# A change to a kernel

A Trainium2 kernel in raw Bass. Each change is traced through the code before it is run; then its result is given, and at the end why.

## The inputs

From the reference program:

~~~python
D_MODEL = 1024
BATCH = 1
SEQ = 1024
DEPTH = 1
DEC_BATCH = 8
DEC_SEQ = 8
PAST_LEN = 4096
PAGE_SIZE = 128
N_META = 16
N_HEADS = 8
QK_NOPE = 64
QK_ROPE = 32
QK_HEAD = QK_NOPE + QK_ROPE
V_HEAD = D_MODEL // N_HEADS
Q_LORA = 3 * D_MODEL // 8
KV_LORA = D_MODEL // 4
POOL_WIDTH = D_MODEL // 2
POOL_WINDOWS = (2, 4, 8, 16)
POOL_GROUPS = len(POOL_WINDOWS)
POOL_GROUP_WIDTH = POOL_WIDTH // POOL_GROUPS
POOL_GROUP_OUT = D_MODEL // POOL_GROUPS
POOL_STATE = max(POOL_WINDOWS) - 1
D_FF = 4 * D_MODEL
ROPE_BASE = 10000.0
EPS = 1e-6
Q_BLOCK = 128
SCALE = QK_HEAD ** -0.5
IN_WIDTHS = (POOL_WIDTH, Q_LORA, KV_LORA, QK_ROPE, 2 * D_MODEL)
D_IN = sum(IN_WIDTHS)
IN_SPLITS = tuple(int(s) for s in np.cumsum(IN_WIDTHS)[:-1])
kernel_name = "hybrid_pool_mla_decoder_step"
_drawn_inputs = setup_inputs
def setup_inputs(seed: int = 0) -> dict:
    key = jax.random.key(seed)
    ks = jax.random.split(key, 26)
    n_pages = PAST_LEN // PAGE_SIZE
    n_used = DEC_BATCH * n_pages
    n_phys = n_used + n_used // 4
    f32 = jnp.float32
    def nrm(k, shape, scale):
        return jax.random.normal(k, shape, f32) * scale
    def gain(k, n):
        return 1.0 + 0.1 * jax.random.normal(k, (n,), f32)
    page_table = jax.random.permutation(ks[5], n_phys)[:n_used].reshape(DEC_BATCH, n_pages).astype(jnp.int32)
    return {
        "x_prompt": nrm(ks[0], (BATCH, SEQ, D_MODEL), 1.0),
        "x_sample": nrm(ks[1], (DEC_BATCH, DEC_SEQ, D_MODEL), 1.0),
        "cache_kv_latent": nrm(ks[2], (n_phys, PAGE_SIZE, KV_LORA), 1.0),
        "cache_k_rope": nrm(ks[3], (n_phys, PAGE_SIZE, QK_ROPE), 1.0),
        "state_pool": nrm(ks[4], (DEC_BATCH, POOL_STATE, POOL_WIDTH), 1.0),
        "page_table": page_table,
        "meta_tokens": nrm(ks[6], (N_META, D_MODEL), 1.0),
        "g_attn": gain(ks[7], D_MODEL),
        "w_in": nrm(ks[8], (D_MODEL, D_IN), D_MODEL ** -0.5),
        "g_q_lat": gain(ks[9], Q_LORA),
        "w_uq": nrm(ks[10], (Q_LORA, N_HEADS * QK_HEAD), Q_LORA ** -0.5),
        "g_kv_lat": gain(ks[11], KV_LORA),
        "g_qn_nope": gain(ks[12], QK_NOPE),
        "g_qn_rope": gain(ks[13], QK_ROPE // 2),
        "w_uk": nrm(ks[14], (KV_LORA, N_HEADS, QK_NOPE), KV_LORA ** -0.5),
        "g_kn_nope": gain(ks[15], QK_NOPE),
        "g_kn_rope": gain(ks[16], QK_ROPE // 2),
        "w_uv": nrm(ks[17], (KV_LORA, N_HEADS, V_HEAD), KV_LORA ** -0.5),
        "w_pool_map": nrm(ks[18], (POOL_GROUPS, POOL_GROUP_WIDTH, POOL_GROUP_OUT), POOL_GROUP_WIDTH ** -0.5),
        "pool_scale": gain(ks[19], D_MODEL),
        "w_o": nrm(ks[20], (D_MODEL, D_MODEL), D_MODEL ** -0.5),
        "g_mlp": gain(ks[21], D_MODEL),
        "w_ff1": nrm(ks[22], (D_MODEL, D_FF), D_MODEL ** -0.5),
        "w_ff2": nrm(ks[23], (D_FF, D_MODEL), D_FF ** -0.5),
    }
def setup_inputs(seed=0):
    import zlib
    import numpy as np
    out = dict(_drawn_inputs(seed))
    spreads = {}
    factors = {'cache_kv_latent': 4.093,
     'cache_k_rope': 7.526,
     'g_q_lat': 8.0,
     'g_qn_nope': 8.0,
     'g_qn_rope': 8.0,
     'g_kn_nope': 8.0,
     'g_kn_rope': 8.0}
    for name, (base, spread) in spreads.items():
        noise = np.random.default_rng([zlib.crc32(name.encode()), seed]).standard_normal(out[name].shape)
        drawn = base * np.exp(spread * noise) if base else spread * noise
        out[name] = __import__('jax').numpy.asarray(drawn.astype(out[name].dtype))
    for name, factor in factors.items():
        out[name] = (out[name] * factor).astype(out[name].dtype)
    return out
~~~

## The kernel

This version passes the check below. Parts that the changes do not touch are left out, as marked.

~~~python
from contextlib import ExitStack
import numpy as np
import concourse.bass as bass
from concourse import mybir
from concourse.alu_op_type import AluOpType as ALU
ACT = mybir.ActivationFunctionType
F32 = mybir.dt.float32
F32R = mybir.dt.float32r
I32 = mybir.dt.int32
AX = mybir.AxisListType
RMAX = bass.bass_isa.ReduceOp.max
P = 128
D = 1024
KD = D // P
# ... lines 15 to 28 left out
VH = 128
# ... lines 30 to 33 left out
GP = 4
# ... lines 35 to 71 left out
def three_pass(nc, out, lh, ll, rh, rl, first, last):
    nc.tensor.matmul(out, lh, rh, start=first, stop=False)
    nc.tensor.matmul(out, lh, rl, start=False, stop=False)
    return nc.tensor.matmul(out, ll, rh, start=False, stop=last)
def f32(ap):
    return ap.bitcast(F32)
def gate_chunks():
    cols = [P * g for g in range(4)]
    for j in range(KD):
        cols += [POOL + LAT + P * j, POOL + LAT + D + P * j]
    return cols
# ... lines 83 to 119 left out
def load_values(nc, A, T, E, p):
    cols = A["w_uv"].rearrange("(k p) h d -> p k (h d)", p=P)[:, :, 2 * VH * p:2 * VH * (p + 1)]
    nc.sync.dma_start(T["w_raw"][:], cols).then_inc(E["w_in"], 16)
def front(nc, A, C, ps, tiles, xh, xl, cTh, cTl, Q, G, y, block, T, E):
# ... lines 124 to 128 left out
    cols = gate_chunks()
    NCH = len(cols)
    with ExitStack() as ctx:
# ... lines 132 to 139 left out
        xn = early("fr_xn", [P, D])
        hsq = early("fr_hsq", [P, 2 * H * QK])
        x = early("fr_x", [P, 2, D])
# ... lines 143 to 195 left out
        def _(sp):
# ... lines 197 to 211 left out
            for c in range(2):
                sp.wait_ge(s["xnd"], N - (N - 1 + c) % 2)
                sp.dma_start(raw[:, c], w_all[:, :, cols[c]:cols[c] + P]).then_inc(mw_in[c], 16)
# ... lines 215 to 220 left out
            for c in range(2, NCH):
                sp.wait_ge(M["wl"], c - 1)
                sp.dma_start(raw[:, c % 2], w_all[:, :, cols[c]:cols[c] + P]).then_inc(mw_in[c % 2], 16)
# ... lines 224 to 235 left out
        def _(pool):
            pool.dma_start(C["g_attn"][:], row(A["g_attn"]).broadcast_to([P, D])).then_inc(gain_in, 16)
# ... lines 238 to 280 left out
        def _(act):
            def copy_qk(i):
                r, par = tiles[i][1], i % 2
# ... lines 284 to 289 left out
                for half in range(2):
                    nc.scalar.activation(qk[0:r, par, 0, 4 * half:4 * half + 4, :],
                                         ps[0:r, 4 + half, 0:4 * QK].rearrange("p (h d) -> p h d", d=QK),
                                         ACT.Copy).then_inc(s["qkc"], 1)
                nc.scalar.activation(qk[0:r, par, 1, :, 0:NOPE], ps[0:r, 6, :].rearrange("p (h d) -> p h d", d=NOPE),
                                     ACT.Copy).then_inc(s["qkc"], 1)
            def square_x(i):
# ... lines 297 to 299 left out
                nc.scalar.activation(junk[0:r, 0:D], x[0:r, i % 2, :], ACT.Square,
# ... lines 301 to 303 left out
            def square_qk(i):
                r, par = tiles[i][1], i % 2
# ... lines 306 to 308 left out
                nc.scalar.activation(hsq[0:r, :], qk[0:r, par].rearrange("p a h d -> p (a h d)"),
# ... lines 310 to 312 left out
            def copy_lat(i):
                r, bank = tiles[i][1], lat_bank(i)
                act.wait_ge(s["latp"], i + 1)
                wait_past(act, s["ropek"], i)
                nc.scalar.activation(lat[0:r, 0:QL], ps[0:r, bank, 0:QL], ACT.Copy).then_inc(s["latc"], 1)
                nc.scalar.activation(lat[0:r, QL:LAT], ps[0:r, bank + 1, 0:LAT - QL], ACT.Copy).then_inc(s["latc"], 1)
# ... lines 319 to 452 left out
        def _(dve):
# ... lines 454 to 463 left out
            def window(u, t, lo, out, g, shape):
                src, w, n = u, 1, shape
                cut = (lambda ap, a, b: ap[:, a:b]) if len(u.shape) == 2 else (lambda ap, a, b: ap[:, :, a:b])
                for s in range(g + 1):
                    dst = t[s % 2]
                    link(nc.vector.tensor_tensor(cut(dst, 2 * w - 1, n), cut(src, 2 * w - 1, n), cut(src, w - 1, n - w),
                                                 ALU.add))
# ... lines 471 to 473 left out
            def mean_x(i):
                r = tiles[i][1]
                dve.wait_ge(s["ssx"], i + 1)
                nc.vector.tensor_scalar(st[0:r, i, 1:2], st[0:r, i, 0:1], 1.0 / D, EPS, ALU.mult, ALU.add).then_inc(s["vx"], 1)
            def rotate(i):
                r, tt, par = tiles[i][1], tiles[i][2], i % 2
                cos, sin = rope_of(tt, r)
                dve.wait_ge(s["qkc"], 3 * i + 2)
                q_rope = qk[0:r, par, 0, :, NOPE:QK]
# ... lines 483 to 489 left out
                nc.vector.tensor_tensor(q_rope, rt[0:r, 0], rt[0:r, 1], ALU.add).then_inc(s["roped"], 1)
                nc.vector.tensor_copy(qk[0:r, par, 1, :, NOPE:QK], b32(ckr[0:r, i % 2, KV:KV + ROPE], ROPE)).then_inc(s["roped"], 1)
# ... lines 492 to 501 left out
            def scale_qk(i):
                r, par = tiles[i][1], i % 2
                S = lambda a, b: st[0:r, i, a:b]
                dve.wait_ge(s["sq"], i + 1)
                nc.vector.tensor_reduce(S(16, 32), hsq[0:r, :].rearrange("p (h d) -> p h d", d=QK), AX.X,
                                        ALU.add).then_inc(s["ssh"], 1)
                dve.wait_ge(s["ssh"], i + 1)
                nc.vector.tensor_scalar(S(32, 48), S(16, 32), 1.0 / QK, EPS, ALU.mult, ALU.add).then_inc(s["vh"], 1)
# ... lines 510 to 512 left out
                allh = qk[0:r, par].rearrange("p a h d -> p (a h) d")
                nc.vector.tensor_tensor(allh, allh, S(64, 80).unsqueeze(2).broadcast_to([r, 2 * H, QK]),
                                        ALU.mult).then_inc(s["norm"], 1)
            def mean_lat(i):
                r = tiles[i][1]
                dve.wait_ge(s["ss2"], 2 * i + 2)
                nc.vector.tensor_scalar(st[0:r, i, 5:6], st[0:r, i, 3:4], 1.0 / QL, EPS, ALU.mult, ALU.add).then_inc(s["v2"], 1)
                nc.vector.tensor_scalar(st[0:r, i, 6:7], st[0:r, i, 4:5], 1.0 / KV, EPS, ALU.mult, ALU.add).then_inc(s["v2"], 1)
# ... lines 521 to 529 left out
            def scale_lat(i):
# ... lines 531 to 549 left out
                nc.vector.tensor_tensor(ckr[0:r, i % 2, KV:KV + ROPE], krt[0:r, 0, :], krt[0:r, 1, :],
                                        ALU.add).then_inc(s["ropek"], 1)
# ... lines 552 to 649 left out
        def _(pe):
            def turn_heads(i, half):
# ... lines 652 to 655 left out
                for a, bank, done, read in ((0, 0, "qtp", "qtc"), (1, 1, "ktp", "ktc")):
                    wait_past(pe, s[read], 2 * i + half)
                    for h in range(4 * half, 4 * half + 4):
                        last = nc.tensor.transpose(ps[0:QK, bank, (h % 4) * P:(h % 4) * P + r],
# ... lines 660 to 671 left out
            def latent(i, k, part):
                r, x0 = tiles[i][1], tiles[i][3]
                a, b = ((0, QL), (QL, LAT))[part]
                return three_pass(nc, ps[0:r, lat_bank(i) + part, 0:b - a], xh[:, k, x0:x0 + r], xl[:, k, x0:x0 + r],
# ... lines 676 to 687 left out
            def queries_and_keys(i):
# ... lines 689 to 701 left out
                for k in range(2):
                    last = three_pass(nc, ps[0:r, 6, :], cTh[:, k, c0:c0 + r], cTl[:, k, c0:c0 + r],
# ... lines 704 to 806 left out
def prompt_attention(nc, A, C, ps, cTh, cTl, Q, G, m, B, arrived, c_rows, block, T, E):
    NK = TP // P + 1
    QC = 512
    NT = QC // P
# ... lines 811 to 856 left out
    last_in = lambda bank, n: max(i for i in range(n) if bank_of[i] == bank)
    for n in range(N):
        free = [5, 6] if any(m - 2 <= n <= m + 1 for m in long_tiles.values()) else [4, 5, 6]
        bank_of.append(min(free, key=lambda bank: last_in(bank, n) if bank in bank_of else -1))
    with ExitStack() as ctx:
# ... lines 862 to 870 left out
        S = {k: sem("pa_" + k) for k in ("mask", "padded", "scores", "max", "exp", "rden", "scaled", "t", "hi", "lo", "pv", "out", "m")}
# ... lines 872 to 874 left out
        def row_of(t):
            tile, at = next(home for home in prob if t in home[1])
            a = sum(wide[at[0]:t])
# ... lines 878 to 993 left out
        def _(dve):
# ... lines 995 to 1003 left out
            def gate(j):
# ... lines 1005 to 1013 left out
                nc.vector.tensor_tensor(mixed[:, u % 2], mixed[:, u % 2], gm[:, u % 2, 0], ALU.add).then_inc(S["m"], 1)
            for n in range(N + 3):
                if n >= N:
                    gate(n - 3)
                    continue
# ... lines 1019 to 1043 left out
        def _(pe):
            def score(s):
                u, t = s // NT, tile_of(s)
                h, _qc = units[u]
                tile = slice(P * t, P * (t + 1))
# ... lines 1049 to 1057 left out
                for a, b, at in chunks_of(t):
                    from_ = max(a, seen[t] - P)
                    last = three_pass(nc, flat[:, at:at + b - a], qh[h % 2][:, tile], ql[h % 2][:, tile], kh[h % 2][:, a:b],
                                      kl[h % 2][:, a:b], True, from_ >= b)
                    if from_ < b:
                        c = from_ - (seen[t] - P)
                        last = nc.tensor.matmul(flat[:, at + from_ - a:at + b - a], late_r[:], ident_r[:, c:c + b - from_],
                                                start=False, stop=True)
                last.then_inc(S["scores"], 1)
            def product(j):
# ... lines 1068 to 1074 left out
                vcols = slice((h % 2) * VH, (h % 2 + 1) * VH)
                last = three_pass(nc, ps[:, 7, a:b], vh[0:r, (h // 2) % 2, kt, vcols], vl[0:r, (h // 2) % 2, kt, vcols],
# ... lines 1077 to 1080 left out
            for n in range(N + 3):
                if n < N:
# ... lines 1083 to 1087 left out
                    bank = bank_of[n]
                    if bank in bank_of[:n]:
                        pe.wait_ge(S["lo"], last_in(bank, n) + 1)
                    over = [s for s in long_tiles if long_tiles[s] <= n]
                    if bank == 4 and over:
                        pe.wait_ge(S["exp"], max(over) + 1)
                    if kind == "value":
                        if n == first_value[p]:
                            pe.wait_ge(S["w_lo"], p + 1)
                        r = slice(TS + P * i, TS + P * i + keys_of[i])
                        for rc in range(2):
                            last = three_pass(nc, ps[0:keys_of[i], bank, 0:2 * VH], cTh[:, rc, r], cTl[:, rc, r],
                                              w_h[p % 2][:, rc, :], w_l[p % 2][:, rc, :], rc == 0, rc == 1)
                    else:
# ... lines 1102 to 1106 left out
                        for t in range(max(NT * qc, i - 1), NT * qc + NT):
                            last = nc.tensor.transpose(ps[0:keys_of[i], bank, P * (t % NT):P * (t % NT) + P],
# ... lines 1109 to 1166 left out
    sp = nc.sync
# ... lines 1168 to 1180 left out
def sample_attention(nc, A, C, ps, B, arrived, block):
    HQ = H * NNEW
    HALF = H // 2 * NOPE
    NP = 4
    parts = [slice(2 * GP * i, 2 * GP * (i + 1)) for i in range(NP)]
    with ExitStack() as ctx:
# ... lines 1187 to 1197 left out
        S = {k: sem("sa_" + k) for k in (
            "transposed", "hi", "lo", "krt", "krhi", "krlo", "q", "kn", "sq", "ssq", "rope", "ropec", "summed", "krsq", "krss",
            "var", "sd", "rinv", "scaled", "most", "newcopied", "pair", "lmax", "turned", "top", "spread", "gmax",
            "shifted", "exp", "prob_hi", "prob_lo", "const", "c_hi", "c_lo", "ctx", "ctx_copied", "folded", "rden", "ctxn", "mask0", "mask1", "mask", "zeros", "ones", "uk_hi", "uk_lo",
            "ukt", "ukt_c", "qr_hi", "qr_lo", "qt", "qt_hi", "qt_lo", "new", "s_new", "first", "second", "apart", "lower", "scaled_first", "joined")}
# ... lines 1203 to 1224 left out
        def pe_step(pe, g, valid):
# ... lines 1226 to 1246 left out
            def page(j):
# ... lines 1248 to 1254 left out
                keys = slice(j * P, (j + 1) * P)
                a, b = ps[:, kn_bank(j), 0:HALF + HQ], ps[:, kn_bank(j) + 1, 0:HALF]
                for rc in range(2):
                    hi, lo = cTh[:, p1, rc, keys], cTl[:, p1, rc, keys]
                    wa, wb = B["wq"][:, x // GS % 2, rc], B["w_late"][:, rc]
                    three_pass(nc, a, hi, lo, wa[:, 0, :], wa[:, 1, :], rc == 0, rc == 1)
                    last = three_pass(nc, b, hi, lo, wb[:, 0, :], wb[:, 1, :], rc == 0, rc == 1)
# ... lines 1262 to 1300 left out
            if valid(0):
# ... lines 1302 to 1304 left out
                hi, lo = (qrz[:, (b * 2 + part) * GP * HQ:(b * 2 + part + 1) * GP * HQ] for part in range(2))
                three_pass(nc, ps[:, 2, P:P + GP * HQ], krTh[:, g % 2, :], krTl[:, g % 2, :], hi, lo, True, True
# ... lines 1307 to 1321 left out
        def first_half(pe, t0, t1):
            for t in range(t0, t1):
                if t in (0, parts[1].start):
# ... lines 1325 to 1329 left out
        def act_step(act, g, valid):
# ... lines 1331 to 1338 left out
            def exponential(i):
# ... lines 1340 to 1342 left out
                piece = prob[:, b % 2, slice(parts[i].start, parts[i].stop + (i == NP - 1)), :]
# ... lines 1344 to 1384 left out
        def shift(eng, op, e, b, pieces):
# ... lines 1386 to 1388 left out
            for i in pieces:
                span = slice(parts[i].start, parts[i].stop + (i == NP - 1))
# ... lines 1391 to 1393 left out
        def dve_step(dve, g, valid):
            p1 = (g - 1) % 2
            def probabilities(j):
                if last_of(g, 5):
                    b = (g - 5) // GS
                    dve.wait_ge(S["prob_hi"], b * NP + j + 1)
                    nc.vector.tensor_tensor(prob_hl[:, parts[j], 1, :], prob[:, b % 2, parts[j], :], f32(prob_hl[:, parts[j], 0, :]),
                                            ALU.subtract).then_inc(S["prob_lo"], 1)
            def scores_and_norms(j):
# ... lines 1403 to 1409 left out
                nc.vector.tensor_tensor(summed[:, p1, j * HQ:(j + 1) * HQ], ps[:, kn_bank(j), HALF:HALF + HQ],
                                        rope[:, p1, j * HQ:(j + 1) * HQ], ALU.add).then_inc(S["summed"], 1)
                nc.vector.tensor_reduce(ss[:, p1, j * H:(j + 1) * H], sq[:, j % 2, :].rearrange("p (h d) -> p h d", d=NOPE),
                                        AX.X, ALU.add).then_inc(S["ssq"], 1)
# ... lines 1414 to 1480 left out
            if valid(1):
                dve.wait_ge(S["krsq"], g)
                nc.vector.tensor_reduce(krss[:, p1, :], krsq[:, p1, :, :], AX.X, ALU.add).then_inc(S["krss"], 1)
                dve.wait_ge(S["krss"], g)
                dve.wait_ge(S["ssq"], 4 * g)
                nc.vector.tensor_tensor(var[:, p1, :].rearrange("p (t h) -> p t h", h=H),
                                        ss[:, p1, :].rearrange("p (t h) -> p t h", h=H),
                                        krss[:, p1, :].unsqueeze(2).broadcast_to([P, GP, H]), ALU.add).then_inc(S["var"], 1)
        def pool_step(pool, g, valid):
            if last_of(g, 5):
# ... lines 1491 to 1493 left out
                for i in range(NP):
                    pool.wait_ge(S["exp"], b * NP + i + 1)
                    nc.gpsimd.tensor_tensor(turn[:, i:i + 1], eps[0:1, :], eps[0:1, :], ALU.mult)
                    nc.gpsimd.tensor_copy(prob_hl[:, parts[i], 0, :], prob[:, b % 2, parts[i], :]).then_inc(S["prob_hi"], 1)
# ... lines 1498 to 1526 left out
        qt_view = lambda part, rc: B["qt"][:, :, rc, part, :].rearrange("p b (h q) -> p b h q", h=H)
        keys_of = lambda part: ((B["wq"][:, 0, :, part, 0:HALF], w_uk[:, :, 0:HALF]), (B["wq"][:, 1, :, part, 0:HALF], w_uk[:, :, 0:HALF]),
                                (B["w_late"][:, :, part, :], w_uk[:, :, HALF:2 * HALF]))
        qrz_of = lambda j, part: B["qrz"][ROPE * j:ROPE * (j + 1), :, part, j, :].rearrange("p b (h q) -> p b h q", h=H)
        qr_of = lambda j: qr[ROPE * j:ROPE * (j + 1)].rearrange("p h (b q) -> p b h q", b=NSEQ)
        @block.tensor
        def _(pe):
# ... lines 1534 to 1553 left out
            for t in range(NPAGE // 2, NPAGE):
                if t in (parts[NP // 2].start, parts[NP - 1].start):
# ... lines 1556 to 1577 left out
        def _(dve):
# ... lines 1579 to 1582 left out
            nc.vector.tensor_tensor(B["fold"][:], C["ident"][:, 0:HQ], C["ident"][:, HQ:P], ALU.add)
# ... lines 1584 to 1600 left out
            nc.vector.tensor_tensor(B["s_new"][0:TS].rearrange("p b (h q) -> p b h q", h=H), per_seq(ps[0:TS, 7, :]),
                                    mask[:].unsqueeze(2).broadcast_to([TS, NSEQ, H, NNEW]), ALU.add).then_inc(S["s_new"], 1)
# ... lines 1603 to 1620 left out
def tail(nc, A, C, ps, room, B, m_rows, G, x_tiles, results, block, SA):
    NF = FF // FB
    NGR = 3
    LAP = 2 * NGR
    NS = NF * NGR
    NT = 9
# ... lines 1627 to 1631 left out
    with ExitStack() as ctx:
# ... lines 1633 to 1643 left out
        h8 = sb("h8", [P, D])
# ... lines 1645 to 1649 left out
        raw2 = sb("f_raw2", [P, 2, D])
        xn0 = room[:, 0:D]
# ... lines 1652 to 1657 left out
        w2h = late_h[:, 0:2 * D].rearrange("p (a n) -> p a n", a=2)
        w2l = late_l[:, 0:2 * D].rearrange("p (a n) -> p a n", a=2)
        zh = late_h[:, 2 * D:2 * D + 4 * 384].rearrange("p (b a n) -> p b a n", b=2, a=2)
        zl = late_l[:, 2 * D:2 * D + 4 * 384].rearrange("p (b a n) -> p b a n", b=2, a=2)
        z = room[:, D:D + 2 * 384].rearrange("p (a n) -> p a n", a=2)
        junk = raw2[:, 0, :]
        xn = [xn0, raw2[:, 1, :]]
        h07 = m
        h = [h07[:, t, :] for t in range(8)] + [h8[:]]
        gain = C["g_attn"]
        ctxT = h8[:].rearrange("p (c b h q) -> p c b h q", c=2, b=NSEQ, h=H)
        gs = gain[:].rearrange("p (w h n) -> p w h n", w=2, h=H)
        uv_in, gates_in = sem("sv_uv"), sem("sv_gates")
        in_o = [sem(f"o_w{i}") for i in range(4)]
        m_in = [sem(f"o_m{t}") for t in range(KD)]
        x_in = [sem(f"o_x{t}") for t in range(NT)]
        g_in = sem("o_gain")
        in1, in2, stored = sem("f_in1"), sem("f_in2"), sem("f_stored")
        folded = sem("f_folded")
        S = {k: sem("f_" + k) for k in ("ctx_turned", "ctx_copied", "values", "gated", "m8", "mh8", "ml8", "mh", "ml", "woh", "wol", "p", "h", "h8z", "ss", "var", "sd", "r", "xn", "tp", "hi",
                                        "lo", "w1h", "w1l", "w2h", "w2l", "p1", "relu", "z", "zh", "side", "zl", "p2", "y")}
        w_o = A["w_o"].rearrange("(k p) n -> p k n", p=P)
        w1 = A["w_ff1"].rearrange("(k p) f -> p k f", p=P)
        w2 = A["w_ff2"].rearrange("(c p) n -> p c n", p=P)
        @block.sync
        def _(sp):
            def load_m(k):
                sp.dma_start(m[:, k, :], m_rows[k]).then_inc(m_in[k], 16)
            def load_o(i):
                half, k = i // KD, i % KD
                if i >= 4:
                    sp.wait_ge(S["wol"], i - 3)
                sp.dma_start(o_raw[:, i % 4, :], w_o[:, k, 512 * half:512 * half + 512]).then_inc(in_o[i % 4], 16)
            sp.wait_ge(SA["ctx"], NG - 12)
            sp.dma_start(raw2[:], A["w_uv"].rearrange("(k p) h d -> p k (h d)", p=P)).then_inc(uv_in, 16)
            sp.wait_ge(SA["rope"], NG)
            for i in range(3):
                load_o(i)
            sp.wait_ge(SA["ctx"], NG - GS)
            for k in range(4):
                load_m(k)
            sp.wait_ge(SA["newcopied"], NSEQ)
            sp.wait_ge(SA["lmax"], NSEQ + 1)
            load_o(3)
            sp.wait_ge(SA["scaled"], NG)
            for w in range(2):
                sp.dma_start(gs[:, w], G[:, :, w, SEQ:TOK].rearrange("j p n -> p j n")).then_inc(gates_in, 16)
            for k in (4, 5):
                load_m(k)
            load_o(4)
            sp.wait_ge(SA["second"], 1)
            load_m(6)
            load_o(5)
            load_m(7)
            load_o(6)
            load_o(7)
            for i in range(KD, 2 * KD):
                load_o(i)
                if i == KD:
                    sp.wait_ge(S["m8"], 1)
                    sp.dma_start(gain[:], row(A["g_mlp"]).broadcast_to([P, D])).then_inc(g_in, 16)
            sp.wait_ge(S["wol"], 2 * KD)
            sp.dma_start(raw1[:], w1[:, :, 0:FB]).then_inc(in1, 16)
            sp.wait_ge(S["ss"], NT)
            sp.wait_ge(S["tp"], 2 * (NT - 1))
            sp.dma_start(raw2[:], w2[:, 0:2, :]).then_inc(in2, 16)
            with sp.Fori(1, NF) as fb:
                sp.wait_ge(S["w1l"], fb)
                sp.dma_start(raw1[:], w1[:, :, bass.ds(fb * FB, FB)]).then_inc(in1, 16)
                sp.wait_ge(S["w2l"], fb)
                sp.dma_start(raw2[:], w2[:, bass.ds(fb * 2, 2), :]).then_inc(in2, 16)
            y_p, y_s = results
            for n in range(NGR - 1):
                sp.wait_ge(S["y"], 6 * (NS - NGR) + 6 * (n + 1))
                sp.dma_start(y_p[:, 3 * n:3 * n + 3, :], h07[:, 3 * n:3 * n + 3, :]).then_inc(stored, 16)
            last = 6 * (NS - 1)
            sp.wait_ge(folded, 2)
            sp.dma_start(y_s, h8[0:TS, :]).then_inc(stored, 16)
            sp.wait_ge(S["y"], last + 4)
            sp.dma_start(y_p[:, 6, :], h07[:, 6, :]).then_inc(stored, 16)
# ... lines 1738 to 1745 stand in the diff
                pool.wait_ge(S["ml"], t + 1)
                pool.dma_start(h[t], x_tiles[t]).then_inc(x_in[t], 16)
            pool.wait_ge(S["values"], 1)
            nc.gpsimd.memset(h8[TS:P, :], 0.0).then_inc(S["h8z"], 1)
            pool.dma_start(h8[0:TS, :], x_tiles[8]).then_inc(x_in[8], 16)
        def steps(emit, eng):
            for t in range(LAP):
                emit(eng, t, t, 0, lambda x, t=t: 0 <= t - x, True)
            with eng.Fori(1, NS // LAP) as lap:
                for k in range(LAP):
                    emit(eng, k, lap * LAP + k, lap, lambda x: True, True)
            for t in range(NS, NS + 3):
                emit(eng, t % LAP, t, t // LAP, lambda x, t=t: t - x < NS, False)
        def side_count(lap, k, a):
            return 4 * lap + (2 * ((k - 2) // NGR) + a + 1)
        def square(t):
            r = tiles[t][1]
            nc.scalar.wait_ge(S["h"], NT + t + 1)
            nc.scalar.activation(junk[0:r, :], h[t][0:r, :], ACT.Square, accum_out=st[0:r, t, 0:1]).then_inc(S["ss"], 1)
            nc.scalar.wait_ge(S["var"], t + 1)
            nc.scalar.activation(st[0:r, t, 2:3], st[0:r, t, 1:2], ACT.Sqrt).then_inc(S["sd"], 1)
        def turned(t, half):
            bank = 6 if t == NT - 1 else 2 * (t % 2)
            return ps[:, bank + half, :].rearrange("p (a b) -> p a b", b=P)[:, :, 0:tiles[t][1]]
        def columns(x, t, half):
            return x[:, 4 * half:4 * half + 4, P * t:P * t + tiles[t][1]]
        def high(t):
            for half in range(2):
                nc.scalar.wait_ge(S["tp"], 2 * t + half + 1)
                nc.scalar.activation(columns(mh, t, half), turned(t, half), ACT.Copy).then_inc(S["hi"], 1)
        def low(t):
            for half in range(2):
                nc.vector.wait_ge(S["hi"], 2 * t + half + 1)
                nc.vector.tensor_tensor(columns(ml, t, half), turned(t, half), f32(columns(mh, t, half)),
                                        ALU.subtract).then_inc(S["lo"], 1)
        def transpose_tile(pe, t):
            r = tiles[t][1]
            pe.wait_ge(S["xn"], t + 1)
            if 2 <= t < NT - 1:
                pe.wait_ge(S["lo"], 2 * (t - 1))
            for k in range(KD):
                last = nc.tensor.transpose(turned(t, k // 4)[:, k % 4, :], xn[t % 2][0:r, k * P:(k + 1) * P],
                                           C["ident"][0:r, 0:r])
                if k % 4 == 3:
                    last.then_inc(S["tp"], 1)
        def pe_step(pe, k, t, lap, valid, more):
            if valid(2):
                n, par, wp = (k - 2) % NGR, k % 2, ((k - 2) % LAP) // NGR
                fb = lap * 2 + (k - 2) // NGR
                pe.wait_ge(S["w1l"], fb + 1)
                if not valid(5):
                    pe.wait_ge(S["lo"], (14, 16, 18)[n])
                c0, w = groups[n][0], width[n]
                for a in range(2):
                    if valid(4):
                        pe.wait_ge(S["relu"], 2 * t + (a - 7))
                    for kk in range(KD):
                        last = three_pass(nc, ps[:, 2 * par + a, 0:w], w1h[:, wp, kk, a * P:(a + 1) * P],
                                          w1l[:, wp, kk, a * P:(a + 1) * P], mh[:, kk, c0:c0 + w], ml[:, kk, c0:c0 + w],
                                          kk == 0, kk == KD - 1)
                    last.then_inc(S["p1"], 1)
                    if not valid(3) and a == 0:
                        transpose_tile(pe, NT - 1)
            if valid(3):
                n, par, wp = (k - 3) % NGR, (k + 1) % 2, ((k - 3) % LAP) // NGR
                fb = lap * 2 + (k - 3) // NGR
                pe.wait_ge(S["w2l"], fb + 1)
                pe.wait_ge(S["zl"], 2 * t - 4)
                for i, (tile, half) in enumerate(pieces[n]):
                    bank = 4 + (6 * ((k - 3) % LAP) + i) % 4
                    if valid(4) or i >= 4:
                        pe.wait_ge(S["y"], 6 * t + (i - 21))
                    elif i == 0:
                        pe.wait_ge(S["h"], 2 * NT)
                    elif i == 2:
# ... lines 1821 to 1829 stand in the diff
                        for a in range(2):
                            nc.tensor.matmul(ps[0:TS, bank, :], both[a][:, 0:TS], w2l[:, a, out], start=False, stop=False)
                        last = nc.tensor.matmul(ps[:, bank, :], both[1], w2h[:, 1, out], start=False, stop=True)
                    last.then_inc(S["p2"], 1)
        def w1_high(act, k, fb):
            act.wait_ge(in1, 16 * (fb + 1))
            nc.scalar.activation(w1h[:, k // NGR], raw1[:], ACT.Copy).then_inc(S["w1h"], 1)
        def act_step(act, k, t, lap, valid, more):
            if k % NGR == 0 and valid(3):
                fb = lap * 2 + (k // NGR - 1)
                act.wait_ge(in2, 16 * (fb + 1))
                if valid(6):
                    act.wait_ge(S["p2"], 18 * fb)
                nc.scalar.activation(w2h, raw2[:], ACT.Copy).then_inc(S["w2h"], 1)
            if more and k % NGR == 1 and valid(2):
                fb = lap * 2 + k // NGR
                if valid(6):
                    act.wait_ge(S["p1"], 6 * fb - 6)
                w1_high(act, k, fb)
            if valid(2):
                n, par = (k - 2) % NGR, k % 2
                w = width[n]
                for a in range(2):
                    act.wait_ge(S["p1"], 2 * t + (a - 3))
                    if valid(3):
                        act.wait_ge(S["zl"], 2 * t + (a - 5))
                    nc.scalar.activation(z[:, a, 0:w], ps[:, 2 * par + a, 0:w], ACT.Relu).then_inc(S["relu"], 1)
                    if not valid(3) and a == 0:
                        high(NT - 1)
                for a in range(2):
                    act.wait_ge(S["z"], 2 * t + (a - 3))
                    if valid(4):
                        act.wait_ge(S["p2"], 6 * t - 18)
                    nc.scalar.activation(zh[:, par, a, 0:w], z[:, a, 0:w], ACT.Copy).then_inc(S["zh"], 1)
        def w1_low(dve, k, fb):
            dve.wait_ge(S["w1h"], fb + 1)
            nc.vector.tensor_tensor(w1l[:, k // NGR], raw1[:], f32(w1h[:, k // NGR]), ALU.subtract).then_inc(S["w1l"], 1)
        def dve_step(dve, k, t, lap, valid, more):
            if k % NGR == 0 and valid(3):
                dve.wait_ge(S["w2h"], lap * 2 + k // NGR)
                nc.vector.tensor_tensor(w2l, raw2[:], f32(w2h), ALU.subtract).then_inc(S["w2l"], 1)
            if more and k % NGR == 1 and valid(2):
                w1_low(dve, k, lap * 2 + k // NGR)
            if valid(2):
                n, par = (k - 2) % NGR, k % 2
                w = width[n]
                for a in range(2):
                    dve.wait_ge(S["relu"], 2 * t + (a - 3))
                    nc.vector.tensor_tensor(z[:, a, 0:w], z[:, a, 0:w], z[:, a, 0:w], ALU.mult).then_inc(S["z"], 1)
                    if not valid(3) and a == 0:
                        low(NT - 1)
                for a in range(2):
                    dve.wait_ge(S["zh"], 2 * t + (a - 3))
                    if n == NGR - 1:
                        nc.vector.tensor_tensor(zh[:, par, a, w:w + TS], z[:, a, w - TS:w], f32(zh[:, par, a, w - TS:w]),
                                                ALU.subtract).then_inc(S["side"], 1)
                        w = w - TS
                        dve.wait_ge(S["side"], side_count(lap, k, a))
                    nc.vector.tensor_tensor(zl[:, par, a, 0:w], z[:, a, 0:w], f32(zh[:, par, a, 0:w]),
                                            ALU.subtract).then_inc(S["zl"], 1)
                    w = width[n]
            if valid(3):
                n = (k - 3) % NGR
                for i, (tile, half) in enumerate(pieces[n]):
# ... lines 1894 to 1899 stand in the diff
                        nc.vector.tensor_tensor(part[0:TS], part[0:TS], part[TS:2 * TS], ALU.add).then_inc(folded, 1)
        @block.tensor
        def _(pe):
            def product(half, k, n):
                t, r = tiles[n % NT]
                bank = 4 + n % 4 if half else n % 8
                return three_pass(nc, ps[0:r, bank, :], mh[:, k, P * t:P * t + r], ml[:, k, P * t:P * t + r],
                                  woh[half][:, k, :], wol[half][k], k == 0, k == KD - 1)
            def head(k, ns):
                pe.wait_ge(S["wol"], k + 1)
                pe.wait_ge(S["ml"], k + 1)
                for n in ns:
                    last = product(0, k, n)
                    if k == KD - 1:
                        last.then_inc(S["p"], 1)
            pe.wait_ge(SA["gmax"], NSEQ + 1)
            pe.wait_ge(SA["summed"], GP * NG)
            pe.wait_ge(SA["sq"], GP * NG)
            pe.wait_ge(SA["scaled_first"], 1)
            head(0, (0, 1, 2, 4))
            pe.wait_ge(SA["ctxn"], NSEQ)
            for rc in range(2):
                for b in range(NSEQ):
                    last = nc.tensor.transpose(ps[:, 5 + rc, b * TS:(b + 1) * TS], ctxs[:, b, rc * P:(rc + 1) * P],
                                               C["ident"][0:TS, 0:TS])
                last.then_inc(S["ctx_turned"], 1)
            head(0, (3,))
            head(1, range(5))
            pe.wait_ge(uv_in, 16)
            pe.wait_ge(S["ctx_copied"], 2)
            for j in range(H):
                for rc in range(2):
                    last = nc.tensor.matmul(ps[:, 7, j * TS:(j + 1) * TS], raw2[:, rc, j * VH:(j + 1) * VH],
                                            ctxT[:, rc, :, j, :], start=rc == 0, stop=rc == 1)
            last.then_inc(S["values"], 1)
            for k in range(2):
                head(k, (5, 6))
            pe.wait_ge(S["gated"], 1)
            for k in range(2):
                head(k, (7,))
            for k in range(2, KD):
                head(k, range(NT - 1))
            for n in range(NT - 1, 2 * NT):
                half, i = n // NT, n % NT
                if half:
                    pe.wait_ge(S["h"], n - 3)
                else:
                    pe.wait_ge(S["h"], 1)
                    pe.wait_ge(S["ml8"], 1)
                for k in range(KD):
                    if i == 0:
                        pe.wait_ge(S["wol"], KD * half + k + 1)
                    last = product(half, k, n)
                last.then_inc(S["p"], 1)
                if half and i >= 1:
                    transpose_tile(pe, i - 1)
            steps(pe_step, pe)
        @block.scalar
        def _(act):
            act.wait_ge(SA["kn"], GP * NG)
            for i in range(2 * KD):
                half, k = i // KD, i % KD
                if i == 3:
                    for rc in range(2):
                        act.wait_ge(S["ctx_turned"], rc + 1)
                        nc.scalar.activation(ctxT[:, rc].rearrange("p b h q -> p (b h q)"), ps[:, 5 + rc, :], ACT.Copy
                                             ).then_inc(S["ctx_copied"], 1)
                    act.wait_ge(SA["first"], 1)
                act.wait_ge(in_o[i % 4], 16 * (i // 4 + 1))
                if i == KD:
                    act.wait_ge(S["m8"], 1)
                    nc.scalar.activation(mh[:, :, SEQ:TOK], m8[:], ACT.Copy).then_inc(S["mh8"], 1)
                nc.scalar.activation(woh[half][:, k, :], o_raw[:, i % 4, :], ACT.Copy).then_inc(S["woh"], 1)
                if not half:
                    act.wait_ge(m_in[k], 16)
                    nc.scalar.activation(mh[:, k, 0:SEQ], m[:, k, :], ACT.Copy).then_inc(S["mh"], 1)
            for t in range(NT):
                square(t)
                if t >= 1:
                    high(t - 1)
                if t == 3:
# ... lines 1981 to 1986 stand in the diff
                half, (t, r) = n // NT, tiles[n % NT]
                bank = 4 + n % 4 if half else n % 8
                dve.wait_ge(S["p"], n + 1)
                part = h[t][0:r, 512 * half:512 * half + 512]
                nc.vector.tensor_tensor(part, part, ps[0:r, bank, :], ALU.add).then_inc(S["h"], 1)
            end = NSEQ - 1
            dve.wait_ge(SA["first"], 1)
            dve.wait_ge(SA["lower"], 1)
            nc.vector.tensor_scalar(B["acc"][:], ps[0:HQ, 2, 0:KV + 1], B["lower"][:, 0:1], None, ALU.mult).then_inc(SA["scaled_first"], 1)
            for k in range(KD):
                if k == 2:
                    dve.wait_ge(SA["second"], 1)
                    dve.wait_ge(SA["scaled_first"], 1)
                    nc.vector.tensor_tensor(B["acc"][:], B["acc"][:], ps[0:HQ, 3, 0:KV + 1], ALU.add).then_inc(SA["joined"], 1)
                    dve.wait_ge(SA["joined"], 1)
                    nc.vector.reciprocal(B["rden"][:, end:end + 1], B["acc"][:, KV:KV + 1]).then_inc(SA["rden"], 1)
                    dve.wait_ge(SA["rden"], NSEQ)
                    nc.vector.tensor_scalar(ctxs[:, end, :], B["acc"][:, 0:KV], B["rden"][:, end:end + 1], None, ALU.mult).then_inc(SA["ctxn"], 1)
                if k == 4:
                    dve.wait_ge(S["values"], 1)
                    dve.wait_ge(gates_in, 32)
                    nc.vector.tensor_tensor(m8[:], ps[:, 7, :].rearrange("p (h n) -> p h n", h=H), gs[:, 1], ALU.mult
                                            ).then_inc(S["gated"], 1)
                    dve.wait_ge(S["gated"], 1)
                    nc.vector.tensor_tensor(m8[:], m8[:], gs[:, 0], ALU.add).then_inc(S["m8"], 1)
                dve.wait_ge(S["woh"], k + 1)
                nc.vector.tensor_tensor(wol[0][k], o_raw[:, k % 4, :], f32(woh[0][:, k, :]), ALU.subtract).then_inc(S["wol"], 1)
                dve.wait_ge(S["mh"], k + 1)
                nc.vector.tensor_tensor(ml[:, k, 0:SEQ], m[:, k, :], f32(mh[:, k, 0:SEQ]), ALU.subtract).then_inc(S["ml"], 1)
            dve.wait_ge(S["mh8"], 1)
            nc.vector.tensor_tensor(ml[:, :, SEQ:TOK], m8[:], f32(mh[:, :, SEQ:TOK]), ALU.subtract).then_inc(S["ml8"], 1)
            for k in range(KD):
                i = KD + k
                dve.wait_ge(S["woh"], i + 1)
                nc.vector.tensor_tensor(wol[1][k], o_raw[:, i % 4, :], f32(woh[1][:, k, :]), ALU.subtract).then_inc(S["wol"], 1)
            for n in range(NT):
                dve.wait_ge(x_in[n], 16)
                add(n)
            dve.wait_ge(g_in, 16)
            dve.wait_ge(S["h8z"], 1)
            for t in range(NT):
                r = tiles[t][1]
                add(NT + t)
                dve.wait_ge(S["ss"], t + 1)
                nc.vector.tensor_scalar(st[0:r, t, 1:2], st[0:r, t, 0:1], 1.0 / D, EPS, ALU.mult, ALU.add).then_inc(S["var"], 1)
                dve.wait_ge(S["sd"], t + 1)
                nc.vector.reciprocal(st[0:r, t, 3:4], st[0:r, t, 2:3]).then_inc(S["r"], 1)
                dve.wait_ge(S["r"], t + 1)
                if t >= 2:
                    dve.wait_ge(S["tp"], 2 * (t - 1))
                nc.vector.scalar_tensor_tensor(out=xn[t % 2][0:r, :], in0=h[t][0:r, :], scalar=st[0:r, t, 3:4],
                                               in1=gain[0:r, :], op0=ALU.mult, op1=ALU.mult).then_inc(S["xn"], 1)
                if t >= 1:
                    low(t - 1)
                if t == 3:
                    w1_low(dve, 1, 0)
            steps(dve_step, dve)
def program(nc, A, y):
    with ExitStack() as whole:
        sb, _sem = allocator(nc, whole)
        ps = whole.enter_context(nc.psum_tensor("ps", [P, 8, 512], F32))
        C = {
            "ident": sb("ident", [P, P]), "rope": sb("rope", [P, INNER_ROPE_TILES * 64]),
            "g_attn": sb("g_attn_b", [P, D]), "g_ql": sb("g_ql_b", [P, QL]), "g_kv": sb("g_kv_b", [P, KV]),
            "gqk": sb("gqk", [QK, 1]), "pages": sb("pages", [1, NSEQ * NPAGE], I32),
        }
        Q = [nc.dram_tensor(name, (QK, H, TS + TP), F32).ap() for name in ("q_rows", "k_rows")]
        c_rows, kr_rows = nc.dram_tensor("c_rows", (TS, KV), F32).ap(), nc.dram_tensor("kr_rows", (TS, ROPE), F32).ap()
        G = nc.dram_tensor("gated", (KD, P, 2, TOK), F32).ap()
        m = nc.dram_tensor("mixed", (KD, P, SEQ), F32).ap()
        xs = A["x_sample"].rearrange("b q n -> (b q) n")
        xp = A["x_prompt"].rearrange("b (t p) n -> (b t) p n", p=P)
        tiles = [([(0, TS, xs), (TS, TS + META, A["meta_tokens"])], TS + META, 0, SEQ, 0,
                  [(0, TS, y["c_s"], y["kr_s"]), (TS, TS + META, y["c_p"][0, 0:META, :], y["kr_p"][0, 0:META, :]),
                   (0, TS, c_rows, kr_rows)])]
        for t in range(8):
            a = META + P * t
            tiles.append(([(0, P, xp[t])], P, 1 + t, P * t, TS + a, [(0, P, y["c_p"][0, a:a + P, :], y["kr_p"][0, a:a + P, :])]))
        B = sample_tiles(nc, C)
        arrived = {k: nc.alloc_semaphore("sa_in_" + k) for k in ("uk", "qk", "qr", "rows", "zeros")}
# ... lines 2067 to 2081 left out
        with ExitStack() as rest:
# ... lines 2083 to 2086 left out
            y_p = y["y_p"].rearrange("b (t p) n -> p (b t) n", p=P)
            tail(nc, A, C, ps, room, B, m, G, [xp[t] for t in range(8)] + [xs],
                 (y_p, y["y_s"].rearrange("b q n -> (b q) n")), block, SA)
# ... lines 2090 to 2092 left out
_OUTS = [("y_p", (1, SEQ, D)), ("y_s", (NSEQ, NNEW, D)), ("c_p", (1, TP, KV)), ("kr_p", (1, TP, ROPE)),
         ("state_p", (1, STATE, POOL)), ("c_s", (TS, KV)), ("kr_s", (TS, ROPE)), ("state_s", (NSEQ, STATE, POOL))]
def kernel(**inputs):
# ... lines 2096 to 2099 left out
    for name in _INS:
        a = np.ascontiguousarray(inputs[name])
        arrays["in_" + name] = a
        A[name] = nc.dram_tensor("in_" + name, a.shape, mybir.dt.from_np(a.dtype), kind="ExternalInput").ap()
    table = rope_table()
    arrays["rope_table"] = table
    A["rope_table"] = nc.dram_tensor("rope_table", table.shape, F32, kind="ExternalInput").ap()
# ... lines 2107 to 2110 left out
    got = {name: r.results[0]["out_" + name] for name, _ in _OUTS}
    got["c_s"] = got["c_s"].reshape(NSEQ, NNEW, KV)
    got["kr_s"] = got["kr_s"].reshape(NSEQ, NNEW, ROPE)
    return tuple(got[n] for n in ("y_p", "y_s", "c_p", "kr_p", "state_p", "c_s", "kr_s", "state_s"))
~~~

## The check

Each version is built for the chip and then run in the instruction-level simulator with its race detector on. The run must end, and the outputs must be finite and agree with the reference within bounds. A version can fail by a data race, a semaphore race, a deadlock, NaN or inf, wrong values, a read of memory that it has not written, or a refusal by the build. The simulator fills memory that was never written with NaN and refuses most reads of bytes that still belong to an earlier tile.

## Change 1, to the kernel above

~~~diff
--- before.py
+++ after.py
@@ -1738,8 +1738,8 @@
             sp.wait_ge(S["y"], last + 5)
             sp.dma_start(y_p[:, 7, 0:512], h07[:, 7, 0:512]).then_inc(stored, 16)
             sp.wait_ge(S["y"], last + 6)
-            sp.dma_start(y_p[:, 7, 512:D], h07[:, 7, 512:D]).then_inc(stored, 16)
-            sp.wait_ge(stored, 16 * (NGR - 1 + 4))
+            sp.dma_start(y_p[:, 7, 512:768], h07[:, 7, 512:768]).then_inc(stored, 16)
+            sp.wait_ge(stored, 16 * (NGR - 1 + 5))
         @block.gpsimd
         def _(pool):
             for t in range(8):
@@ -1821,9 +1821,15 @@
                         pe.wait_ge(S["lo"], 2 * NT)
                     tc, out = (tile % NGR) * P, slice(512 * half, 512 * half + 512)
                     if tile < 8:
-                        for a in range(2):
-                            last = three_pass(nc, ps[:, bank, :], zh[:, par, a, tc:tc + P], zl[:, par, a, tc:tc + P],
-                                              w2h[:, a, out], w2l[:, a, out], a == 0, a == 1)
+                        parts = 1 if valid(2) or i < 5 else 2
+                        for q in range(parts):
+                            at = slice(512 // parts * q, 512 // parts * (q + 1))
+                            cols = slice(512 * half + at.start, 512 * half + at.stop)
+                            for a in range(2):
+                                last = three_pass(nc, ps[:, bank, at], zh[:, par, a, tc:tc + P], zl[:, par, a, tc:tc + P],
+                                                  w2h[:, a, cols], w2l[:, a, cols], a == 0, a == 1)
+                            if q + 1 < parts:
+                                last.then_inc(S["p2"], 1)
                     else:
                         both = [zh[:, par, a, tc:tc + 2 * TS] for a in range(2)]
                         nc.tensor.matmul(ps[:, bank, :], both[0], w2h[:, 0, out], start=True, stop=False)
@@ -1894,6 +1900,12 @@
                     bank = 4 + (6 * ((k - 3) % LAP) + i) % 4
                     part = h[tile][:, 512 * half:512 * half + 512]
                     dve.wait_ge(S["p2"], 6 * t + (i - 17))
+                    if i == 5 and not valid(2):
+                        nc.vector.tensor_tensor(part[:, 0:256], part[:, 0:256], ps[:, bank, 0:256], ALU.add).then_inc(S["y"], 1)
+                        dve.wait_ge(S["p2"], 6 * t + (i - 16))
+                        nc.vector.tensor_tensor(part[:, 256:512], part[:, 256:512], ps[:, bank, 256:512], ALU.add
+                                                ).then_inc(S["y"], 1)
+                        continue
                     nc.vector.tensor_tensor(part, part, ps[:, bank, :], ALU.add).then_inc(S["y"], 1)
                     if tile == NT - 1 and not valid(2):
                         dve.wait_ge(S["y"], 6 * (NS - 1) + i + 1)
@@ -1981,6 +1993,8 @@
                     w1_high(act, 1, 0)
             act.wait_ge(S["p"], 2 * NT)
             steps(act_step, act)
+            act.wait_ge(S["y"], 6 * NS + 1)
+            act.dma_start(results[0][:, 7, 768:D], h07[:, 7, 768:D]).then_inc(stored, 16)
         @block.vector
         def _(dve):
             def add(n):
~~~

### Trace

1. The hunks, in order.
- Hunk 1 (sync queue): the last store of `y_p[:, 7, ...]` shrinks from columns 512:1024 to 512:768. The final wait on `stored` goes from 16·6 = 96 to 16·7 = 112.
- Hunk 2 (`pe_step`): for `i == 5` with `valid(2)` false, the product is split into two groups, `ps[:, bank, 0:256]` and `ps[:, bank, 256:512]`, in one bank. One extra increment of `S["p2"]` follows the first group.
- Hunk 3 (`dve_step`): in the same case, two adds of 256 columns replace one add of 512. There are two increments of `S["y"]` and a new wait `6 * t + (i - 16)` on `S["p2"]`.
- Hunk 4 (scalar queue): a wait on `S["y"]` for `6 * NS + 1`, then a DMA of `h07[:, 7, 768:D]` to `results[0]`, incrementing `stored`.

2. Which trip takes the new branch? `D_FF` = 4096, and each block loads two 128-row chunks (`w2[:, bass.ds(fb * 2, 2), :]`), so NF = 16 and NS = 48. In `steps`, the prologue has `valid(x)` as `0 <= t - x`, so `valid(3)` implies `valid(2)`: t = 3, 4, 5 keep `parts = 1`. Inside the `Fori` (for example t = 24) `valid` is always true. The epilogue runs t = 48, 49, 50 with `t - x < 48`. `valid(2)` holds for t = 48 and 49 and fails for t = 50, where `valid(3)` still holds (47 < 48). The split therefore happens once, at t = 50, k = 50 % 6 = 2.

3. Which piece and bank? n = (2 − 3) % 3 = 2. The definition of `pieces` is left out. After the stores of tiles 0 to 5, the sync queue stores `y_s`, then tile 6 after `last + 4`, tile 7 columns 0:512 after `last + 5`, and the rest after `last + 6`. That places i = 5 at tile 7, half 1, which takes the `tile < 8` branch. The bank is 4 + (6·5 + 5) % 4 = 4 + 35 % 4 = 7. Both groups land in bank 7, on all 128 partitions, so on all four quadrants.

4. Count of `S["p2"]`. Steps t = 3..49 give 47·6 = 282. At t = 50, pieces i = 0..4 bring it to 283..287. For i = 5, q = 0 increments to 288 through `if q + 1 < parts`. The unchanged `last.then_inc(S["p2"], 1)` after the branch gives 289 on the last matmul of q = 1. The vector waits are `6 * t + (i - 17)` = 300 − 12 = 288 and `6 * t + (i - 16)` = 289. Both are reached, and only the tensor engine increments this semaphore. The Trainium skill, page "TensorE: Matmul & The Clock Gate", states that matmuls start and end in program order, so 288 means group q = 0 is complete and 289 means q = 1 is complete. The scalar waits on `p2` (`18 * fb` = 270 at t = 48, `6 * t - 18` = 276 at t = 49) lie below the added increment.

5. Count of `S["y"]`. Before t = 50 it stands at 282 = `last`. Pieces 0..4 give 283..287, the first new add gives 288, the second 289. The sync queue waits for `last + 6` = 288 and reads `h07[:, 7, 512:768]`, which is `part[:, 0:256]` of half 1, written by the add that posts 288. The scalar queue waits for 6·48 + 1 = 289 and reads columns 768:1024, written by the add that posts 289. The `continue` skips the unsplit add, which the two new adds replace, and the `tile == NT - 1` fold, and tile 7 is not tile 8. Each store reads bytes its own wait covers.

6. Count of `stored`. Sync: two stores in `range(NGR - 1)`, then `y_s`, tile 6, tile 7 columns 0:512 and tile 7 columns 512:768, six in all. Scalar: one. Seven times 16 is 112, which equals the final wait. That value is the full total, so every increment is needed to meet it. The destinations 512:768 and 768:1024 are disjoint and together cover the old range. A plain fp32 copy from SBUF to DRAM is legal from the scalar queue.

7. Does the second `start=True` spoil the first group's sum? In q = 0, a = 0 opens with `start=first` true and a = 1 accumulates; all six matmuls precede q = 1 in order. The opening matmul of q = 1 clears the written-bits of the whole bank but leaves the data, and no later matmul adds to columns 0:256. Each group multiplies `w2h[:, a, cols]` and `w2l[:, a, cols]` with `cols` = 512:768, then 768:1024, matching `at`. The values are those of the unsplit product.

8. Is reuse of bank 7 guarded at entry? At i = 5 the tensor engine waits for `S["y"]` ≥ 6·50 + (5 − 21) = 284. The previous user of bank 7 in this step is i = 1 (4 + 31 % 4 = 7), whose add posts 282 + 2 = 284. That wait orders both groups after the earlier read.

9. Is the first new add ordered against the second group? The tensor stream at t = 50, i = 5 is: the wait for `y` ≥ 284, six matmuls into `ps[:, 7, 0:256]` with `p2` → 288, then at once six matmuls into `ps[:, 7, 256:512]` with `p2` → 289. No wait stands in the `q` loop. The vector engine passes `p2` ≥ 288 and reads `ps[:, bank, 0:256]`. Its increment of `y` to 288 is awaited by the sync queue only; the tensor engine's last wait on `y` was 284. The wait for 289 comes after this read, not before it. So the vector read of bank 7 and the tensor writes of q = 1 into bank 7 have no order in either direction, and both are released at the same point. The columns are disjoint, but the Trainium skill, page "PSUM — Partial Sum Buffer", states that a TensorE write and a VectorE read on one bank and quadrant collide even at different addresses, and that guarding must go by bank and quadrant. This is a PSUM bank conflict on all four quadrants of bank 7.

10. The second add reads `ps[:, 7, 256:512]` after `p2` ≥ 289, when the tensor engine has finished its stream. Its SBUF operand `part[:, 256:512]` is disjoint from the first add's and from the sync store of 512:768, which may overlap it in time. One PSUM input per instruction is legal, and no buffer grows.

11. Weighing. The semaphore totals match (steps 4 to 6), so neither a hang nor an ambiguous wait is expected. The arithmetic and the operands hold (steps 7 and 10). The one fault is in step 9: the missing order between the add on `ps[:, bank, 0:256]` and the q = 1 matmuls is in the program on every schedule. The version is forecast to fail at t = 50 as a data race, a bank conflict on bank 7. The remaining doubt is the granularity at which the detector tracks PSUM, which is not printed.

Verdict before the run: it fails with a data race (chance of passing: 7 in 100).

### Result

The version failed with a data race.

~~~text
PsumBankConflict: PSUM bank conflict (core 0): DVE READ(ps) and the earlier PE WRITE(ps) both use PSUM bank 7, partitions 0-31, and nothing orders them: the earlier instruction is PE instruction #12492 and engine DVE is only synchronized with PE instructions through #12486.
Prior Instruction I-24094 :  PE Matmult out=[dt.float32@ps_set+3840:[[4096, 128], [1, 256]]] in=[dt.float32r@f_late_h_set+1792:[[4096, 128], [1, 256]], dt.float32r@f_late_l_set+3328:[[3584, 128], [1, 128]]] start_tensor_calc=False stop_tensor_calc=True tile_size=(128, 128) tile_position=(0, 0)  update:S[f_p2]++1
Current Instruction I-25155 : DVE TensorTensor wait:S[f_p2]>=288 out=[dt.float32@t_m_set+7680:[[8192, 128], [1, 256]]] in=[dt.float32@t_m_set+7680:[[8192, 128], [1, 256]], dt.float32@ps_set+3584:[[4096, 128], [1, 256]]] op=AluOpType.add  update:S[f_y]++1
~~~

## Trying a fix

Step 9 found it: PE #12492, posting `f_p2` 289, writes bank 7 at offset 3840, while the DVE add at 3584 waits only for 288, through #12486. The second group needs another bank; bank 0 is idle by then, and the split adds and stores stay.

~~~diff
--- before.py
+++ after.py
@@ -1827,5 +1827,5 @@
                             cols = slice(512 * half + at.start, 512 * half + at.stop)
                             for a in range(2):
-                                last = three_pass(nc, ps[:, bank, at], zh[:, par, a, tc:tc + P], zl[:, par, a, tc:tc + P],
+                                last = three_pass(nc, ps[:, (bank, 0)[q], at], zh[:, par, a, tc:tc + P], zl[:, par, a, tc:tc + P],
                                                   w2h[:, a, cols], w2l[:, a, cols], a == 0, a == 1)
                             if q + 1 < parts:
@@ -1904,5 +1904,5 @@
                         nc.vector.tensor_tensor(part[:, 0:256], part[:, 0:256], ps[:, bank, 0:256], ALU.add).then_inc(S["y"], 1)
                         dve.wait_ge(S["p2"], 6 * t + (i - 16))
-                        nc.vector.tensor_tensor(part[:, 256:512], part[:, 256:512], ps[:, bank, 256:512], ALU.add
+                        nc.vector.tensor_tensor(part[:, 256:512], part[:, 256:512], ps[:, 0, 256:512], ALU.add
                                                 ).then_inc(S["y"], 1)
                         continue
~~~

The first add reads bank 7 while the second group writes bank 0. The last Relu of bank 0 belongs to t = 48, and the tensor engine at t = 50 has waited for `zl` at 96, which follows `relu` at 96. No count changes and no space is added. The remaining risk is a hidden fault in the scalar queue's store, which shares `stored` with the sync queue; its waits and total add up, so a pass is likely. Chance of passing: 92 in 100.

The patched version passed the check.

The pass confirms that the second group and its add can use bank 0, whose last reader the existing wait on `zl` already covers; the patched version was not run on a chip. The patch cures the fault with no added wait and keeps the split adds and both stores. It gives up only sole use of banks 4 to 7 for this product. The code shows no other split group to mend.

## Why change 1 failed

The message and the Trainium skill, page "PSUM — Partial Sum Buffer", give the rule: two engines on one bank and quadrant collide even at disjoint columns. By that page, such an overlap on a chip raises a collision error, and the reader can get wrong data. Before the change, the single add waited for the piece's only increment, posted after all its matmuls.

The trace in hindsight. The forecast of failure was right, and step 9 decided it. Step 2 rested on the left-out `FB`, inferring 16 blocks from the two-chunk loads of `w2`. Step 3 rested on the left-out `pieces`, inferring tile 7, half 1 from the store waits. The message bears both out: the wait value 288 fits t = 50, and the add's SBUF offset 7680 = 7·1024 + 512 is tile 7, half 1. It also settles the doubt of step 11: between two engines the detector tracks PSUM by bank and partition range, not by address. The patched version passed with the counts of steps 4 to 6 unchanged, and no second fault showed.

To carry over. When one PSUM product is split so that its first part can be read early, check which bank the later part's matmuls write. Disjoint columns of the same bank and quadrant still collide with the reader, so the later part needs another bank or another quadrant, ordered after its last reader by a new wait or one already there, or an order against the early read.
